# A change to a kernel

A Trainium2 kernel in raw Bass. Each change is traced through the code before it is run; then its result is given, and at the end why.

## The inputs

From the reference program:

~~~python
D_MODEL = 1024
BATCH = 1
SEQ = 1024
DEPTH = 1
D_MIX = D_MODEL
HEAD_DIM = 64
NSA_HEADS = 8
NSA_KV_HEADS = 2
NSA_GROUP = NSA_HEADS // NSA_KV_HEADS
D_NSA = NSA_HEADS * HEAD_DIM
D_KV = NSA_KV_HEADS * HEAD_DIM
D_CONV = D_MIX - D_NSA
CONV_GROUPS = D_CONV // HEAD_DIM
CONV_WIDTH = 3
N_BRANCH = 3
ROPE_THETA = 500000.0
ROT_DIM = HEAD_DIM // 4
CMP_LEN = 32
CMP_STRIDE = 16
CMP_HIDDEN = 2 * HEAD_DIM
SEL_BLOCK = 64
SEL_TOPK = 16
WINDOW = 512
Q_BLOCK = 64
EPS = 1e-6
NEG_INF = -1e30
FORCE_SCORE = 1e9
SPLIT_SIZES = (D_NSA, 6 * D_KV, N_BRANCH * NSA_HEADS, D_NSA, D_CONV, D_CONV, D_CONV, D_CONV)
D_IN = sum(SPLIT_SIZES)
SPLIT_POINTS = tuple(int(v) for v in np.cumsum(SPLIT_SIZES)[:-1])
kernel_name = "hybrid_nsa_shortconv_layer"
_drawn_inputs = setup_inputs
def setup_inputs(seed: int = 0) -> dict:
    key = jax.random.key(seed)
    ks = jax.random.split(key, 17)
    L = DEPTH
    def nrm(k, shape, scale):
        return jax.random.normal(k, shape, jnp.float32) * scale
    f_in = CMP_LEN * HEAD_DIM
    return {
        "x": nrm(ks[0], (BATCH, SEQ, D_MODEL), 1.0),
        "norm_w": 1.0 + nrm(ks[1], (L, D_MODEL), 0.01),
        "w_in": nrm(ks[2], (L, D_MODEL, D_IN), D_MODEL ** -0.5),
        "q_norm_w": 1.0 + nrm(ks[3], (L, HEAD_DIM), 0.01),
        "k_norm_w": 1.0 + nrm(ks[4], (L, N_BRANCH, HEAD_DIM), 0.01),
        "cmp_k_pos": nrm(ks[5], (L, CMP_LEN, HEAD_DIM), 0.02),
        "cmp_k_w1": nrm(ks[6], (L, f_in, CMP_HIDDEN), f_in ** -0.5),
        "cmp_k_b1": nrm(ks[7], (L, CMP_HIDDEN), 0.01),
        "cmp_k_w2": nrm(ks[8], (L, CMP_HIDDEN, HEAD_DIM), CMP_HIDDEN ** -0.5),
        "cmp_v_pos": nrm(ks[9], (L, CMP_LEN, HEAD_DIM), 0.02),
        "cmp_v_w1": nrm(ks[10], (L, f_in, CMP_HIDDEN), f_in ** -0.5),
        "cmp_v_b1": nrm(ks[11], (L, CMP_HIDDEN), 0.01),
        "cmp_v_w2": nrm(ks[12], (L, CMP_HIDDEN, HEAD_DIM), CMP_HIDDEN ** -0.5),
        "conv_w": nrm(ks[13], (L, CONV_WIDTH, D_CONV), CONV_WIDTH ** -0.5),
        "conv_b": nrm(ks[14], (L, D_CONV), 0.01),
        "w_out": nrm(ks[15], (L, D_MIX, D_MODEL), D_MIX ** -0.5),
    }
def setup_inputs(seed=0):
    import zlib
    import numpy as np
    out = dict(_drawn_inputs(seed))
    spreads = {}
    factors = {'norm_w': 6.551,
     'q_norm_w': 64.0,
     'k_norm_w': 64.0,
     'cmp_k_pos': 64.0,
     'cmp_k_b1': 64.0,
     'cmp_v_pos': 64.0,
     'cmp_v_b1': 200.0,
     'conv_b': 200.0,
     'cmp_k_w1': 7.113,
     'cmp_k_w2': 7.083,
     'cmp_v_w1': 6.85,
     'cmp_v_w2': 5.699}
    for name, (base, spread) in spreads.items():
        noise = np.random.default_rng([zlib.crc32(name.encode()), seed]).standard_normal(out[name].shape)
        drawn = base * np.exp(spread * noise) if base else spread * noise
        out[name] = __import__('jax').numpy.asarray(drawn.astype(out[name].dtype))
    for name, factor in factors.items():
        out[name] = (out[name] * factor).astype(out[name].dtype)
    return out
~~~

## The kernel

This version passes the check below. Parts that the changes do not touch are left out, as marked.

~~~python
from contextlib import ExitStack
import numpy as np
import concourse.bass as bass
from concourse import mybir
F32 = mybir.dt.float32
F32R = mybir.dt.float32r
BF16 = mybir.dt.bfloat16
U16 = mybir.dt.uint16
ALU = mybir.AluOpType
ACT = mybir.ActivationFunctionType
AX = mybir.AxisListType
P = 128
SEQ = 1024
DM = 1024
NT = SEQ // P
NK = DM // P
HD = 64
HEADS, GROUPS = 8, 2
GH = HEADS // GROUPS
ROT = 8
CMP_STRIDE, CMP_LEN = 16, 32
CB = SEQ // CMP_STRIDE
# ... lines 23 to 27 left out
ENTRIES = [("q", 0, 512, 0), ("kv", 768, 256, 0), ("kv", 1024, 280, 1), ("kc", 512, 256, 0),
           ("w1", 0, 256, 0), ("z", 1304, 256, 0), ("w1", 1, 256, 1)]
E_Q, E_KV0, E_KV1, E_KC, E_W0, E_Z, E_W1 = range(7)
# ... lines 31 to 45 left out
S_KV, S_CK, S_X, S_ONE, NSTAT = 64, 96, 97, 105, 106
TILES = [("z", 2, 1560), ("z", 3, 1688)]
for t in range(4):
    TILES += [("ch", t, 1816 + P * t), ("cc", t, 2840 + P * t), ("cb", t, 2328 + P * t), ("cz", t, 3352 + P * t)]
NTILES = len(TILES)
NF = 2 * NTILES
# ... lines 52 to 56 left out
P_CW, P_CB, P_B1, P_POS, P_W2, NPAR = 0, 12, 16, 18, 50, 178
# ... lines 58 to 81 left out
def unit_at(k, first, every=8):
    u, rest = divmod(k - first, every)
    return u if rest == 0 and 0 <= u < 8 * NT * 2 // every else None
# ... lines 85 to 87 left out
def output_at(k):
    return unit_at(k, 13)
# ... lines 90 to 103 left out
def side_ends(k, group):
    return [p // 8 for p in side_parts(k, group) if p % 8 == 7]
def step_of(p):
    return next(k for k in range(STEPS) if p < SIDE_AT[2 * k + 2])
# ... lines 108 to 121 left out
OUT_0 = 8 * NF
# ... lines 123 to 132 left out
def mixc_half_at(k):
    for m in range(NT):
        if step_of(OUT_0 + 16 * m - (5 if m else 1)) == k:
            return m
    return None
def mixn_half_at(k):
    for m in range(LAST):
        if step_of(OUT_0 + 16 * m) == k:
# ... lines 141 to 147 stand in the diff
def wout_piece(j):
    n, k = divmod(j, NK)
    return KT_ORDER[k], slice(n * 512, (n + 1) * 512)
# ... lines 151 to 161 left out
def hybrid_layer(nc: bass.Bass, x, xcm, wpack, wside, wout, normw, qnorm, knorm, par, const, maskc, out):
    with ExitStack() as ctx:
        def sb(name, shape, dt=F32, c=ctx):
            return c.enter_context(nc.sbuf_tensor(name, shape, dt))
# ... lines 166 to 168 left out
        kend = sb("kend", [P, GROUPS, P + CB], F32R)
        vcmp = sb("vcmp", [CB, GROUPS, P], F32R)
# ... lines 171 to 173 left out
        prm = sb("prm", [P, NPAR])
# ... lines 175 to 183 left out
        mixc = sb("mixc", [P, 4, SEQ])
# ... lines 185 to 188 left out
        with ExitStack() as c:
            woh = sb("woh", [P, NK, DM], F32R, c)
            wol = sb("wol", [P, NK, DM], F32R, c)
            with ExitStack() as d:
# ... lines 193 to 198 left out
                w2h = sb("w2h", [P, 2, HD], F32R, d)
                w2l = sb("w2l", [P, 2, HD], F32R, d)
# ... lines 201 to 203 left out
                ckr = sb("ckr", [P, 2, HD], F32, d)
                cksq = sb("cksq", [P, HD], F32, d)
# ... lines 206 to 213 left out
            with ExitStack() as d:
# ... lines 215 to 223 left out
                ot = sb("ot", [P, 2, P], F32, d)
                th = sb("th", [P, 512], F32, d)
                with ExitStack() as f:
                    ub = sb("ub", [P, SEQ + 2], F32, f)
                with ExitStack() as f:
                    wor[0], wor[1] = (sb(f"wor{s}", [P, 512], F32, f) for s in (0, 1))
        with ExitStack() as c:
            pj = [c.enter_context(nc.psum_tensor(f"pj{s}", [P, 512], F32)) for s in range(4)]
            xt = [c.enter_context(nc.psum_tensor(f"xt{s}", [P, 512], F32)) for s in range(4)]
        with ExitStack() as c:
            sc = [c.enter_context(nc.psum_tensor(f"sc{s}", [P, 1024], F32)) for s in range(2)]
            tp = [c.enter_context(nc.psum_tensor(f"tp{s}", [P, 512], F32)) for s in range(2)]
            po = c.enter_context(nc.psum_tensor("po", [P, 512], F32))
            pf = c.enter_context(nc.psum_tensor("pf", [P, 512], F32))
        def sem(name):
            return ctx.enter_context(nc.semaphore(name))
        const_in, param_in, normw_in = sem("const_in"), sem("param_in"), sem("normw_in")
        x_in = [sem(f"x_in{s}") for s in range(NK + 1)]
# ... lines 242 to 254 left out
        th_ready, q_normed = sem("th_ready"), sem("q_normed")
        blocks_ready, xch_ready, xcl_ready = sem("blocks_ready"), sem("xch_ready"), sem("xcl_ready")
        hid_done, hid_pre, hid_tanh, hid_act = sem("hid_done"), sem("hid_pre"), sem("hid_tanh"), sem("hid_act")
        hdh_ready, hdl_ready, cmp_done = sem("hdh_ready"), sem("hdl_ready"), sem("cmp_done")
        ck_raw, ck_std, cv_hi, cv_ready = sem("ck_raw"), sem("ck_std"), sem("cv_hi"), sem("cv_ready")
        ck_sum = sem("ck_sum")
        keys_normed, kt_done, kt_hi, kt_ready = sem("keys_normed"), sem("kt_done"), sem("kt_hi"), sem("kt_ready")
# ... lines 262 to 265 left out
        f_done, f_tanh, cz_done = sem("f_done"), sem("f_tanh"), sem("cz_done")
        f_free = [sem(f"f_free{s}") for s in range(2)]
        conv_first, conv_done = sem("conv_first"), sem("conv_done")
        wor_in = [sem(f"wor_in{s}") for s in range(4)]
        woh_ready, wol_ready = sem("woh_ready"), sem("wol_ready")
        qd_ready, qh_ready, kend_ready = sem("qd_ready"), sem("qh_ready"), sem("kend_ready")
# ... lines 272 to 275 left out
        pv_done, ot_copied, o_read, mix_ready = sem("pv_done"), sem("ot_copied"), sem("o_read"), sem("mix_ready")
# ... lines 277 to 285 left out
        hdh, hdl = kend[:, 0, 0:P], kend[:, 1, 0:P]
# ... lines 287 to 289 left out
        qn = qp[:, 8 * 512:16 * 512].rearrange("p (t c) -> p t c", t=NT)
        krows = [mixn[:, 2:4, :].rearrange("p a s -> p (a s)"), stage]
        krows = [v.rearrange("p (t g u d) -> p t g u d", t=NT, g=GROUPS, u=2) for v in krows]
        blocks = [mixn[:, 2 * f:2 * f + 2, :] for f in range(2)]
        xsq = [mixn[:, 0, :], mixn[:, 1, :], mixn[:, 2, :]]
        sums = mixn[:, 0, :]
# ... lines 296 to 301 stand in the diff
        kind_of = [kind for kind, *_ in ENTRIES for _ in range(ITEMS.get(kind, 4))]
        for kind, *_ in ENTRIES:
            for _ in range(ITEMS.get(kind, 4)):
# ... lines 305 to 336 left out
        def half_free(eng, h):
# ... lines 338 to 341 left out
            else:
                eng.wait_ge(f_done, h - 2)
        block = ctx.enter_context(nc.Block())
        @block.sync
        def _(sp):
# ... lines 347 to 356 left out
            for hf in range(2):
                sp.dma_start(xk(0)[:, hf * 512:(hf + 1) * 512], xcm[0:P, hf * 512:(hf + 1) * 512]).then_inc(x_in[NK * hf], 16)
# ... lines 359 to 379 left out
            def output_weights(j):
                k, cols = wout_piece(j)
                if j == 0:
                    sp.wait_ge(conv_done, 4)
# ... lines 384 to 390 left out
            sp.wait_ge(f_done, NF)
# ... lines 392 to 405 left out
        def _(pool):
            chain = 0
            def link(ins):
                nonlocal chain
                chain += 1
                ins.then_inc(pool_chain, 1)
                pool.wait_ge(pool_chain, chain)
# ... lines 413 to 422 left out
            def half_lo(h):
                pool.wait_ge(fh_ready, h + 1)
                nc.gpsimd.tensor_tensor(fl[h % 3][:, :], fraw[h % 2][:, :], fh[h % 3][:, :].bitcast(F32), ALU.subtract)\
                    .then_inc(fl_ready, 1)
# ... lines 427 to 432 stand in the diff
                    ins = nc.gpsimd.tensor_copy(qd[:, :, twice, :], src)
                ins.then_inc(qd_ready, 1)
            def copy_last_keys(u):
# ... lines 436 to 438 left out
                nc.gpsimd.tensor_copy(kend[:, g, 0:P], kst[:, 1, g, i * P:(i + 1) * P].bitcast(F32)).then_inc(kend_ready, 1)
            for e in range(NE):
                entry_weights(e)
# ... lines 442 to 448 stand in the diff
            copy_last_keys(1)
            for k in range(STEPS):
                s = k - 1
                if 0 <= s < NS and s // 4 % 2 == 1:
                    i, _ = UNITS[s // 8]
                    pool.wait_ge(recip_ready, s + 1)
# ... lines 455 to 463 stand in the diff
                    half_lo(h)
                for j in wout_at(k):
                    kt, cols = wout_piece(j)
                    pool.wait_ge(woh_ready, j + 1)
                    nc.gpsimd.tensor_tensor(wol[:, kt, cols], wor[j % 4][:, :], woh[:, kt, cols].bitcast(F32), ALU.subtract)\
                        .then_inc(wol_ready, 1)
                m = mixn_half_at(k)
                if m is not None:
                    pool.wait_ge(msh_ready, 2 * m + 2)
                    nc.gpsimd.tensor_tensor(msl[:, 0:4, :], mixn[:, :, m * P:(m + 1) * P],
                                            msh[:, 0:4, :].bitcast(F32), ALU.subtract).then_inc(msl_ready, 1)
                m = mixc_half_at(k)
                if m is not None:
                    pool.wait_ge(msh_ready, 2 * m + 1)
                    nc.gpsimd.tensor_tensor(msl[:, 4:8, :], mixc[:, :, m * P:(m + 1) * P],
                                            msh[:, 4:8, :].bitcast(F32), ALU.subtract).then_inc(msl_ready, 1)
        @block.scalar
        def _(act):
            A = nc.scalar.activation
            def weights(p):
# ... lines 484 to 490 left out
                nc.scalar.copy(wh[s][:, c:c + w], raw[p % 4][:, 0:w]).then_inc(wh_ready, 1)
            def pieces(e):
                return range(FIRST_PIECE[e], FIRST_PIECE[e + 1])
            def channel_hi(k):
                for hf in range(2 if k == 0 else 1):
                    cols = slice(hf * 512, (hf + 1) * 512) if k == 0 else slice(0, SEQ)
                    act.wait_ge(x_in[k + NK * hf], 16)
                    A(hh[:, k, cols], xk(k)[:, cols], ACT.Copy, scale=nw[:, k:k + 1]).then_inc(hh_ready, 1)
            def channel_sq(k):
                if k >= 3:
                    act.wait_ge(sq_added, k - 2)
                A(xsq[1 + k % 2] if k else sums, xk(k), ACT.Square).then_inc(x_sq, 1)
            def scaled_hi(hf, ks):
                cols = slice(hf * 512, (hf + 1) * 512)
                act.wait_ge(item_done, first_item[E_KV1] + 4 * (hf + 1))
                for k in ks:
                    act.wait_ge(xs_ready, 8 * hf + k + 1)
                    nc.scalar.copy(hh[:, k, cols], xk(k)[:, cols]).then_inc(hs_ready, 1)
            def item(e, m):
                kind, _, _, idx = ENTRIES[e]
                n = first_item[e] + m
                bank = qbank(m) if e == E_Q else pj[n % 4]
                act.wait_ge(item_done, n + 1)
                if kind in ("q", "kv"):
                    tk = (0 if kind == "q" else NT + NT * idx) + m
                    if tk >= 2:
                        act.wait_ge(sq_read, tk - 1)
                    if kind == "q":
                        A(sq[:, tk % 2, :], bank[:, :], ACT.Square).then_inc(sq_ready, 1)
                        nc.scalar.copy(qn[:, m, :], bank[:, :]).then_inc(act_rel, 1)
                    else:
                        if idx == 0 and m == 0:
                            act.wait_ge(r_ready, 1)
                        r = stat[:, 2, S_X + m:S_X + m + 1]
                        A(sq[:, tk % 2, 0:128], bank[:, 0:128], ACT.Square, scale=r).then_inc(sq_ready, 1)
                        A(krows[idx][:, m, :, 0, :], bank[:, 0:128].rearrange("p (g d) -> p g d", g=GROUPS), ACT.Copy, scale=r)
                        A(val[:, idx, m, :, 0:HD], bank[:, 128:256].rearrange("p (g d) -> p g d", g=GROUPS), ACT.Copy,
                          scale=r).then_inc(act_rel, 1)
                elif kind == "kc":
                    f, hf = divmod(m, 2)
                    o, s = (0, 16) if hf == 0 else (496, 0)
                    nc.scalar.copy(blocks[f][0:HD, 0, hf * 512:(hf + 1) * 512], bank[0:HD, :])
                    nc.scalar.copy(blocks[f][HD:P, 0, o:o + 512 - s], bank[0:HD, s:512]).then_inc(act_rel, 1)
                elif kind == "z":
                    if m == 0:
                        act.wait_ge(sq_read, 3 * NT)
                    else:
                        act.wait_ge(dve_rel, releases[n - 1][1])
                    A(sq[:, 0, :], bank[:, :], ACT.Tanh, scale=0.5).then_inc(th_ready, 1)
            def key_hi(n, dst):
                act.wait_ge(kt_done, n + 1)
                nc.scalar.copy(dst, xt[n % 2][:, :]).then_inc(kt_hi, 1)
            def hidden(f):
                act.wait_ge(hid_pre, f + 1)
                A(hid[:, 1], hid[:, 0], ACT.Tanh, scale=0.5).then_inc(hid_tanh, 1)
                act.wait_ge(hid_act, f + 1)
                if f == 1:
                    act.wait_ge(cmp_done, 1)
                A(hdh, hid[:, 2], ACT.Copy, scale=0.5).then_inc(hdh_ready, 1)
            def block_hi(f):
                act.wait_ge(blocks_ready, f + 1)
                if f == 1:
                    act.wait_ge(hid_done, 1)
# ... lines 554 to 561 stand in the diff
                nc.scalar.copy(fh[h % 3][:, :], fraw[h % 2][:, :]).then_inc(fh_ready, 1)
            act.wait_ge(scratch_set, 1)
            A(stat[:, 1, S_ONE:S_ONE + 1], stat[:, 0, S_ONE:S_ONE + 1], ACT.Sqrt)
            def root(lo, count, width, done):
                A(stat[:, 1, lo:lo + count], stat[:, 0, lo:lo + count], ACT.Sqrt, scale=1.0 / width,
# ... lines 567 to 593 left out
            nc.scalar.copy(w2h[:, :, :], prm[:, P_W2:P_W2 + 128].rearrange("p (f d) -> p f d", f=2)).then_inc(w2_hi, 1)
# ... lines 595 to 597 left out
            def queries(u):
# ... lines 599 to 602 left out
                nc.scalar.copy(qh[:, :, :], tp[tpn % 2][:, :].rearrange("p (h q) -> p h q", h=GH)).then_inc(qh_ready, 1)
                tpn += 1
            def keys_hi(first, n0, b):
                for n in (first, first + 1):
                    key_hi(n0 + n, kst[:, b, n // 2, (n % 2) * 512:(n % 2 + 1) * 512])
# ... lines 608 to 616 left out
            item(E_KC, 0)
            act.wait_ge(ls_ready, 2 * NK)
            keys_hi(0, 0, 0)
            item(E_KC, 1)
            keys_hi(2, 0, 0)
            block_hi(0)
            item(E_KC, 2)
# ... lines 624 to 656 stand in the diff
                if kind in ("z", "cz"):
                    act.wait_ge(f_done, f + 1)
                    if kind == "cz" and 2 * t + f % 2:
                        act.wait_ge(cz_done, 2 * t + f % 2)
                    if kind == "z" and f >= 1:
                        bank_free(act, f - 1)
                    A(th[:, :], side_bank(f), ACT.Tanh, scale=0.5).then_inc(f_tanh, 1)
                elif kind == "ch":
                    act.wait_ge(f_done, f + 1)
                    nc.scalar.copy(mixc[:, t, cols], side_bank(f)).then_inc(f_free[bank_of(f)], 1)
                elif kind == "cc" and f % 2 == 1:
                    bank_free(act, f - 1)
                    bank_free(act, f)
                    A(mixc[:, t, :], ub[:, 2:2 + SEQ], ACT.Identity, scale=prm[:, P_CW + 3 * t + 2:P_CW + 3 * t + 3],
                      bias=prm[:, P_CB + t:P_CB + t + 1]).then_inc(conv_first, 1)
# ... lines 672 to 687 left out
            def prob_hi(kind):
# ... lines 689 to 693 left out
                nc.scalar.copy(pth[ptn % 2][0:r, :], tp[tpn % 2][0:r, :]).then_inc(pth_ready, 1)
# ... lines 695 to 697 left out
            side(0)
            for k in range(STEPS):
                _, turned = turns_at(k)
                if 1 <= k <= NS:
# ... lines 702 to 710 stand in the diff
                    if u >= 1:
                        act.wait_ge(mix_ready, u)
# ... lines 713 to 718 stand in the diff
                if 0 <= s < NS and s % 4 in ACT_HEADS:
                    act.wait_ge(factor_ready, len(ACT_HEADS) * (s // 4) + ACT_HEADS.index(s % 4) + 1)
                    A(main_probs(s), main_probs(s), ACT.Copy, scale=precip[:, s % 4, 0:1]).then_inc(p_act, 1)
                for f in side_ends(k, 1):
                    if f < NF:
                        side(f)
                for h in halves_at(k):
                    half_hi(h)
# ... lines 727 to 733 stand in the diff
                    act.wait_ge(mix_ready, 2 * m + 2)
                    if m >= 1:
                        act.wait_ge(out_done, 2 * m)
                    nc.scalar.copy(msh[:, 0:4, :], mixn[:, :, m * P:(m + 1) * P]).then_inc(msh_ready, 1)
                if k in LAST_STEPS:
                    g = LAST_STEPS.index(k)
# ... lines 740 to 742 left out
                    nc.scalar.copy(msh[:, 2 * g:2 * g + 2, :], mixn[:, 2 * g:2 * g + 2, LAST * P:]).then_inc(last_hi, 1)
                m = mixc_half_at(k)
                if m is not None:
                    if m == 0:
                        act.wait_ge(f_done, NF)
# ... lines 748 to 750 left out
                    nc.scalar.copy(msh[:, 4:8, :], mixc[:, :, m * P:(m + 1) * P]).then_inc(msh_ready, 1)
# ... lines 752 to 754 left out
        def _(dve):
            V = nc.vector
            chain = 0
            def link(ins):
                nonlocal chain
                chain += 1
                ins.then_inc(dve_chain, 1)
                dve.wait_ge(dve_chain, chain)
# ... lines 763 to 778 left out
            def item(e, m):
                kind, _, _, idx = ENTRIES[e]
                n = first_item[e] + m
                bank = pj[n % 4]
                if kind == "q":
                    dve.wait_ge(sq_ready, m + 1)
                    V.tensor_reduce(stat[:, 0, 8 * m:8 * m + 8], sq[:, m % 2, :].rearrange("p (h d) -> p h d", h=8),
                                    AX.X, ALU.add).then_inc(sq_read, 1)
                    return
                if kind == "kv":
                    tk = NT + NT * idx + m
                    lo = S_KV + 16 * idx + 2 * m
# ... lines 791 to 816 left out
            def channel_lo(k):
                for hf in range(2 if k == 0 else 1):
                    cols = slice(hf * 512, (hf + 1) * 512) if k == 0 else slice(0, SEQ)
                    dve.wait_ge(hh_ready, k + hf + (k > 0) + 1)
                    V.scalar_tensor_tensor(hl[:, k, cols], xk(k)[:, cols], nw[:, k:k + 1], hh[:, k, cols].bitcast(F32),
                                           ALU.mult, ALU.subtract).then_inc(hl_ready, 1)
            def channel_add(k):
# ... lines 824 to 826 left out
                V.tensor_tensor(sums, sums, xsq[1 + k % 2], ALU.add).then_inc(sq_added, 1)
            def rescale(hf, ks):
                cols = slice(hf * 512, (hf + 1) * 512)
                dve.wait_ge(rb_turned, hf + 1)
                for k in ks:
                    V.scalar_tensor_tensor(xk(k)[:, cols], xk(k)[:, cols], nw[:, k:k + 1], xt[2 + hf][:, :],
                                           ALU.mult, ALU.mult).then_inc(xs_ready, 1)
# ... lines 834 to 856 left out
            V.tensor_tensor(rsq, r, r, ALU.mult).then_inc(r_ready, 1)
# ... lines 858 to 868 left out
            V.tensor_tensor(raw_sums, raw_sums, rsq.unsqueeze(2).to_broadcast([P, NT, 8]), ALU.mult).then_inc(q_sums, 1)
            dve.wait_ge(w2_hi, 1)
            V.tensor_tensor(w2l[:, :, :], prm[:, P_W2:P_W2 + 128].rearrange("p (f d) -> p f d", f=2),
                            w2h[:, :, :].bitcast(F32), ALU.subtract).then_inc(w2_ready, 1)
            link(V.tensor_scalar(hnorm[:, 0, :], hnorm[:, 0, :], 0.125, None, ALU.mult))
            tail = hnorm[:, 0:1, 2 * ROT:HD].to_broadcast([P, 3, HD - 2 * ROT])
            link(V.tensor_tensor(hnorm[:, 1:4, 2 * ROT:HD], hnorm[:, 1:4, 2 * ROT:HD], tail, ALU.mult))
            cos = cst[:, C_COS:C_COS + 64].rearrange("p (t r) -> p t r", t=NT)
            sin = cst[:, C_SIN:C_SIN + 64].rearrange("p (t r) -> p t r", t=NT)
            def query_std():
# ... lines 879 to 890 stand in the diff
            def normalise_k(idx):
                inv_std(S_KV + 16 * idx, 16, HD, head_std, 1 + 2 * idx)
                s = stat[:, 2, S_KV + 16 * idx:S_KV + 16 * idx + 16].rearrange("p (t h) -> p t h", t=NT)
                krow = krows[idx]
                v = krow[:, :, :, 0, :]
                tmp = [krow[:, :, :, 1, ROT * k:ROT * (k + 1)] for k in range(4)]
                wide, some = [P, NT, 2, HD], [P, NT, 2, ROT]
# ... lines 898 to 904 left out
            def queries(u):
                nonlocal tpn
                dve.wait_ge(qh_ready, u + 1)
                V.tensor_tensor(ql[:, :, :], tp[tpn % 2][:, :].rearrange("p (h q) -> p h q", h=GH),
                                qh[:, :, :].bitcast(F32), ALU.subtract).then_inc(tp_read, 1)
                tpn += 1
            def keys_lo(first, n0, b):
                for n in (first, first + 1):
                    key_lo(n0 + n, kst[HD:P, b, n // 2, (n % 2) * 512:(n % 2 + 1) * 512])
            def positions(f):
                dve.wait_ge(act_rel, releases[first_item[E_KC] + 2 * f + 1][0])
                dve.wait_ge(dve_rel, releases[first_item[E_KC] + 2 * f + 1][1])
# ... lines 917 to 929 stand in the diff
                dve.wait_ge(hid_done, f + 1)
                link(V.tensor_tensor(hbias[:, f:f + 1], xt[2][:, CB - 1:CB], prm[:, P_B1 + f:P_B1 + f + 1], ALU.add))
                V.tensor_scalar(hid[:, 0], xt[2][:, 0:P], hbias[:, f:f + 1], None, ALU.add).then_inc(hid_pre, 1)
                dve.wait_ge(hid_tanh, f + 1)
                V.scalar_tensor_tensor(hid[:, 2], hid[:, 1], 1.0, hid[:, 0], ALU.add, ALU.mult).then_inc(hid_act, 1)
                dve.wait_ge(hdh_ready, f + 1)
                V.scalar_tensor_tensor(hdl, hid[:, 2], 0.5, hdh.bitcast(F32), ALU.mult, ALU.subtract)\
                    .then_inc(hdl_ready, 1)
            normalise_k(0)
            for m in range(NT):
                item(E_KV1, m)
                if m == 3:
                    query_std()
                if m == 5:
# ... lines 944 to 965 stand in the diff
            link(rope(c, cst[:, C_COSC:C_COSC + ROT], cst[:, C_SINC:C_SINC + ROT], [cktmp[:, k, :] for k in range(4)]))
# ... lines 967 to 989 stand in the diff
                mc = mixc[:, t, cols]
                if kind == "z":
                    dve.wait_ge(f_tanh, f + 1)
                    V.scalar_tensor_tensor(mixn[:, t, cols], th[:, :], 1.0, side_bank(f), ALU.add, ALU.mult)\
                        .then_inc(f_free[bank_of(f)], 1)
                elif kind == "cc":
                    dve.wait_ge(f_done, f + 1)
                    if f % 2 == 0:
                        if t == 0:
                            V.memset(ub[:, 0:2], 0.0)
                        else:
                            dve.wait_ge(conv_done, t)
                    V.tensor_tensor(ub[:, 2 + f % 2 * 512:2 + (f % 2 + 1) * 512], side_bank(f), mc, ALU.mult)\
# ... lines 1003 to 1009 stand in the diff
                    V.scalar_tensor_tensor(th[:, :], th[:, :], 1.0, side_bank(f), ALU.add, ALU.mult)\
# ... lines 1011 to 1022 stand in the diff
                b = w % 2
                main = gate_of(s, 2 if b else 1)
# ... lines 1025 to 1030 left out
                if h in ACT_HEADS:
                    V.tensor_tensor(factor, factor, main, ALU.mult).then_inc(factor_ready, 1)
                else:
                    p = main_probs(s)
                    V.tensor_scalar(p, p, factor, main, ALU.mult, ALU.mult).then_inc(p_dve, 1)
# ... lines 1036 to 1049 left out
            def prob_lo(kind):
# ... lines 1051 to 1053 left out
                V.tensor_tensor(ptl[ptn % 2][0:r, :], tp[tpn % 2][0:r, :], pth[ptn % 2][0:r, :].bitcast(F32),
                                ALU.subtract).then_inc(tp_read, 1)
                tpn += 1
                ptn += 1
            def residual(c):
                dve.wait_ge(out_done, c + 1)
                dve.wait_ge(xo_in[c % 2], 16 * (c // 2 + 1))
                V.tensor_tensor(xo[c % 2][:, :], side_bank(NF + c), xo[c % 2][:, :], ALU.add).then_inc(out_ready, 1)
            queries(0)
            side(0)
            dve.wait_ge(masks_in, 16)
            for k in range(STEPS):
                if k < NS:
                    maxima(k)
# ... lines 1068 to 1087 stand in the diff
                for kind, _ in turned[1:]:
                    prob_lo(kind)
                for f in side_ends(k, 1):
                    if f < NF:
# ... lines 1092 to 1099 stand in the diff
                    V.tensor_tensor(msl[:, 2 * g:2 * g + 2, :], mixn[:, 2 * g:2 * g + 2, LAST * P:],
                                    msh[:, 2 * g:2 * g + 2, :].bitcast(F32), ALU.subtract).then_inc(last_lo, 1)
                if queries_at(k) is not None:
                    queries(queries_at(k))
        @block.tensor
        def _(pe):
            MM = nc.tensor.matmul
            def three(dst, lh, ll, rh, rl, start, stop):
                MM(dst, lh, rh, start=start, stop=False)
                MM(dst, lh, rl, start=False, stop=False)
                return MM(dst, ll, rh, start=False, stop=stop)
            def sums_transposes():
                pe.wait_ge(const_in, 16)
                pe.wait_ge(sq_added, NK - 1)
# ... lines 1114 to 1154 left out
            def item(e, m):
                kind, _, w, _ = ENTRIES[e]
                n = first_item[e] + m
                before = n - 8 if e == E_KV0 and m < 4 else n - 4
                pe.wait_ge(act_rel, releases[before][0])
                if releases[before][1]:
                    pe.wait_ge(dve_rel, releases[before][1])
                bank = pj[n % 4]
                for k in range(NK):
                    if m == 0 and k % 2 == 0:
                        need = FIRST_PIECE[e] - (-(k + 2) * w // piece_width(e))
                        pe.wait_ge(wh_ready, need)
                        pe.wait_ge(wl_ready, need)
                    if e == E_KC and m < 2:
                        pe.wait_ge(hs_ready, 8 * m + k + 1)
                        pe.wait_ge(ls_ready, 8 * m + k + 1)
                    v = SLOT[e]
                    if kind == "kv":
                        s = slice(m * P, (m + 1) * P)
                        c = slice(k * w, (k + 1) * w)
                        ins = three(bank[:, 0:w], hh[:, k, s], hl[:, k, s], wh[v][:, c], wl[v][:, c],
                                    k == 0, k == NK - 1)
                    else:
                        f, hf = divmod(m, 2)
                        s = slice(hf * 512, (hf + 1) * 512)
                        c = slice(k * w + f * P, k * w + (f + 1) * P)
                        ins = three(bank[:, :], wh[v][:, c], wl[v][:, c], hh[:, k, s], hl[:, k, s],
                                    k == 0, k == NK - 1)
                ins.then_inc(item_done, 1)
            def hidden(e, f):
                pe.wait_ge(wh_ready, FIRST_PIECE[e + 1])
                pe.wait_ge(wl_ready, FIRST_PIECE[e + 1])
                pe.wait_ge(xcl_ready, f + 1)
                if f == 1:
                    pe.wait_ge(hid_pre, 1)
                for l in range(CMP_STRIDE):
                    c = slice(l * P, (l + 1) * P)
                    ins = three(xt[2][:, 0:P], wh[SLOT[e]][:, c], wl[SLOT[e]][:, c], xch[:, l, :], xcl[:, l, :],
                                l == 0, l == CMP_STRIDE - 1)
                ins.then_inc(hid_done, 1)
# ... lines 1195 to 1203 stand in the diff
                for n in range(first, last):
                    g, hf = divmod(n, 2)
                    if n0 + n >= 2:
                        pe.wait_ge(kt_ready, n0 + n - 1)
                    for j in range(4):
                        kk = krows[n0 // 4][:, 4 * hf + j, g].rearrange("p u d -> p (u d)")
                        ins = nc.tensor.transpose(xt[(n0 + n) % 2][:, j * P:(j + 1) * P], kk, ident)
                    ins.then_inc(kt_done, 1)
# ... lines 1212 to 1227 left out
            def scores(k):
# ... lines 1229 to 1240 left out
                if w % 2 == 0:
                    o, n = sel_column(i), i + 1
                    first = min(n, 4 - o // P)
# ... lines 1244 to 1252 left out
            def channels(p):
# ... lines 1254 to 1266 left out
                if k == NK - 1:
                    ins.then_inc(f_done, 1)
# ... lines 1269 to 1302 left out
            for m in range(NT):
                item(E_KV1, m)
            for m in range(4):
                item(E_KC, m)
                if m < 2:
# ... lines 1308 to 1325 stand in the diff
            queries(0)
            for p in range(4, SIDE_FIRST):
                channels(p)
# ... lines 1329 to 1332 left out
            def flush():
                nonlocal pending
                if pending is None:
                    return
                n, (kind, j), pt, first, last = pending
# ... lines 1338 to 1345 stand in the diff
                MM(po[:, :], v, ptl[pt % 2][0:r, :], start=False, stop=last).then_inc(pv_done, 1)
            tp_of = {}
            def turn(n, kind, j):
# ... lines 1349 to 1368 left out
            for k in range(STEPS):
                n, turned = turns_at(k)
# ... lines 1371 to 1413 left out
def kernel(x, norm_w, w_in, q_norm_w, k_norm_w, cmp_k_pos, cmp_k_w1, cmp_k_b1, cmp_k_w2,
# ... lines 1415 to 1421 left out
    side = [w3[:, :, col:col + P].reshape(P, -1) for _, _, col in TILES]
# ... lines 1423 to 1425 left out
    ins = {
        "x": a(x)[0], "xcm": a(x)[0].T, "wpack": np.concatenate(packed, 1), "wside": np.concatenate(side, 1), "wout": a(w_out)[0],
        "normw": a(norm_w)[0].reshape(NK, P).T, "qnorm": a(q_norm_w), "knorm": a(k_norm_w)[0], "par": np.concatenate(params, 1),
        "const": constants(), "maskc": mask_constants(),
    }
# ... lines 1431 to 1437 left out
~~~

## The check

Each version is built for the chip and then run in the instruction-level simulator with its race detector on. The run must end, and the outputs must be finite and agree with the reference within bounds. A version can fail by a data race, a semaphore race, a deadlock, NaN or inf, wrong values, a read of memory that it has not written, or a refusal by the build. The simulator fills memory that was never written with NaN and refuses most reads of bytes that still belong to an earlier tile.

## Change 1, to the kernel above

~~~diff
--- before.py
+++ after.py
@@ -141,7 +141,12 @@
             return m
     return None
 CONV_STEPS = [step_of(16 * n + 15) for n in range(NTILES) if TILES[n][0] == "cc"]
-WOUT_STEP = step_of(OUT_0 - 1) + 1
+def conv_pieces_at(k):
+    return [(t, k - c - 1) for t, c in enumerate(CONV_STEPS) if 0 <= k - c - 1 < 4]
+for t, c in enumerate(CONV_STEPS):
+    for hf in range(2):
+        assert step_of(16 * TILES.index(("cb", t, 2328 + P * t)) + 8 * hf + 7) >= c + 2 + 2 * hf
+WOUT_STEP = step_of(OUT_0 - 9) + 1
 LAST_STEPS = (output_step(2 * LAST) + 6, output_step(2 * LAST + 1))
 def wout_at(k):
     return [j for j in range(2 * NK) if WOUT_STEP + j // 2 == k]
@@ -296,6 +301,7 @@
         rb = mixn[:, 1, :].rearrange("p (t c) -> p t c", t=NT)
         xk = lambda k: xlow[:, k, :] if k < 4 else mixc[:, k - 4, :]
         qbank = lambda t: pj[t] if t < 4 else xt[t - 4]
+        cmp_bank = [xt[3][:, 0:HD], xt[2][:, 256:256 + HD]]
         tp_end, pv_end = transposes_until()
         first_item = [sum(items_of(a) for a in range(e)) for e in range(NE + 1)]
         releases, ra, rd = [], 0, 0
@@ -427,6 +433,7 @@
             def copy_queries(u):
                 i, g = UNITS[u]
                 if u >= 1:
+                    pool.wait_ge(q_normed, 2)
                     pool.wait_ge(qh_ready, u)
                 src = qn[:, i, g * 256:(g + 1) * 256].rearrange("p (h d) -> p h d", h=GH)
                 for twice in range(2):
@@ -442,7 +449,7 @@
             for h in range(3):
                 half_lo(h)
             pool.wait_ge(item_done, first_item[E_Z + 1])
-            pool.wait_ge(q_normed, 2)
+            pool.wait_ge(q_normed, 1)
             copy_queries(0)
             pool.wait_ge(kt_ready, 9)
             copy_last_keys(0)
@@ -455,9 +462,10 @@
                     p = cmp_probs(i, s % 4)
                     nc.gpsimd.tensor_scalar(p, p, precip[:, s % 4, 1:2], gate_of(s, 0), ALU.mult, ALU.mult)\
                         .then_inc(cmp_scaled, 1)
-                u = unit_at(k, -6)
+                u = unit_at(k, -5)
                 if u:
                     copy_queries(u)
+                u = unit_at(k, -6)
                 if u is not None and u >= 2:
                     copy_last_keys(u)
                 for h in halves_at(k):
@@ -554,8 +562,7 @@
                 v = blocks[f].rearrange("p g (c l) -> p l g c", l=CMP_STRIDE)
                 o = xch[:, :, :].rearrange("p l (g c) -> p l g c", g=GROUPS)
                 for g in range(GROUPS):
-                    ins = nc.scalar.copy(o[:, :, g], v[:, :, g])
-                ins.then_inc(xch_ready, 1)
+                    nc.scalar.copy(o[:, :, g], v[:, :, g]).then_inc(xch_ready, 1)
             def half_hi(h):
                 act.wait_ge(fraw_in[h % 2], 16 * (h // 2 + 1))
                 half_free(act, h)
@@ -624,33 +631,32 @@
             item(E_KC, 3)
             for p in pieces(E_Z):
                 weights(p)
-            hidden(0)
             for p in pieces(E_W1):
                 weights(p)
+            hidden(0)
+            item(E_Z, 0)
             block_hi(1)
-            item(E_Z, 0)
-            keys_hi(0, 4, 1)
             act.wait_ge(cmp_done, 1)
-            A(cksq[:, :], xt[3][:, 0:HD], ACT.Square).then_inc(ck_raw, 1)
-            nc.scalar.copy(ckr[:, 0, :], xt[3][:, 0:HD]).then_inc(ck_raw, 1)
+            A(cksq[:, :], cmp_bank[0], ACT.Square).then_inc(ck_raw, 1)
+            nc.scalar.copy(ckr[:, 0, :], cmp_bank[0]).then_inc(ck_raw, 1)
             act.wait_ge(ck_sum, 1)
             root(S_CK, 1, HD, ck_std)
+            keys_hi(0, 4, 1)
             item(E_Z, 1)
             keys_hi(2, 4, 1)
+            item(E_Z, 2)
             hidden(1)
+            act.wait_ge(kt_done, 9)
+            nc.scalar.copy(kend[:, :, P:P + CB], xt[0][:, 0:P].rearrange("p (g c) -> p g c", g=GROUPS)).then_inc(kt_hi, 1)
+            for h in range(3):
+                half_hi(h)
+            item(E_Z, 3)
+            act.wait_ge(cmp_done, 2)
+            for g in range(GROUPS):
+                ins = nc.scalar.copy(vcmp[:, g, 0:HD], cmp_bank[1][g * HD:(g + 1) * HD, :])
+            ins.then_inc(cv_hi, 1)
             act.wait_ge(gate_raw, NT)
             A(gate[:, :, :], gate[:, :, :], ACT.Tanh, scale=0.5).then_inc(gate_tanh, 1)
-            half_hi(0)
-            half_hi(1)
-            item(E_Z, 2)
-            act.wait_ge(kt_done, 9)
-            nc.scalar.copy(kend[:, :, P:P + CB], xt[0][:, 0:P].rearrange("p (g c) -> p g c", g=GROUPS)).then_inc(kt_hi, 1)
-            act.wait_ge(cmp_done, 2)
-            for g in range(GROUPS):
-                ins = nc.scalar.copy(vcmp[:, g, 0:HD], xt[3][g * HD:(g + 1) * HD, 0:HD])
-            ins.then_inc(cv_hi, 1)
-            half_hi(2)
-            item(E_Z, 3)
             def side(f):
                 kind, t, _ = TILES[f // 2]
                 cols = slice(f % 2 * 512, (f % 2 + 1) * 512)
@@ -702,9 +708,6 @@
                     exponentials(k - 1)
                 for kind, _ in turned[:1]:
                     prob_hi(kind)
-                for f in side_ends(k, 0):
-                    if f < NF:
-                        side(f)
                 u = output_at(k)
                 if u is not None:
                     act.wait_ge(pv_done, pv_end[2 * u + 1])
@@ -713,6 +716,9 @@
                     o4 = po[:, :].rearrange("p (a b q) -> p a b q", a=2, b=2)
                     nc.scalar.copy(ot[0:HD, :, :], o4[HD:P, :, 0, :])
                     nc.scalar.copy(ot[HD:P, :, :], o4[0:HD, :, 1, :]).then_inc(ot_copied, 1)
+                for f in side_ends(k, 0):
+                    if f < NF:
+                        side(f)
                 for kind, _ in turned[1:]:
                     prob_hi(kind)
                 s = k - 2
@@ -727,7 +733,7 @@
                 for j in wout_at(k):
                     kt, cols = wout_piece(j)
                     act.wait_ge(wor_in[j % 4], 16 * (j // 4 + 1))
-                    act.wait_ge(f_done, NF)
+                    act.wait_ge(f_done, NF - 1 if j < NK else NF)
                     nc.scalar.copy(woh[:, kt, cols], wor[j % 4][:, :]).then_inc(woh_ready, 1)
                 m = mixn_half_at(k)
                 if m is not None:
@@ -879,12 +885,14 @@
                 inv_std(0, 64, HD, head_std, 2)
                 v = stat[:, 2, 0:64].rearrange("p (t h) -> p t h", t=NT)
                 link(V.tensor_tensor(v, v, r.unsqueeze(2).to_broadcast([P, NT, 8]), ALU.mult))
-            def normalise_q(idx):
+            def scale_q(idx):
                 v = qn[:, :, idx * 256:(idx + 1) * 256].rearrange("p t (h d) -> p t h d", h=4)
                 s = stat[:, 2, 0:64].rearrange("p (t h) -> p t h", t=NT)[:, :, 4 * idx:4 * idx + 4]
+                link(V.tensor_tensor(v, v, s.unsqueeze(3).to_broadcast([P, NT, 4, HD]), ALU.mult))
+            def rotate_q(idx):
+                v = qn[:, :, idx * 256:(idx + 1) * 256].rearrange("p t (h d) -> p t h d", h=4)
                 tmp = [qtmp[:, 256 * k:256 * (k + 1)].rearrange("p (t h r) -> p t h r", t=NT, h=4) for k in range(4)]
-                wide, turned, some = [P, NT, 4, HD], [P, NT, 4, 2 * ROT], [P, NT, 4, ROT]
-                link(V.tensor_tensor(v, v, s.unsqueeze(3).to_broadcast(wide), ALU.mult))
+                turned, some = [P, NT, 4, 2 * ROT], [P, NT, 4, ROT]
                 w = hnorm[:, 0, 0:2 * ROT].unsqueeze(1).unsqueeze(1).to_broadcast(turned)
                 link(V.tensor_tensor(v[..., 0:2 * ROT], v[..., 0:2 * ROT], w, ALU.mult))
                 rope(v, cos.unsqueeze(2).to_broadcast(some), sin.unsqueeze(2).to_broadcast(some), tmp).then_inc(q_normed, 1)
@@ -917,13 +925,13 @@
                 V.tensor_copy(blocks[f][:, 0, SEQ - 16:SEQ], prm[:, P_POS + 16 * f:P_POS + 16 * (f + 1)])
                 V.memset(blocks[f][HD:P, 1, SEQ - 16:SEQ], 0.0).then_inc(blocks_ready, 1)
             def block_lo(f):
-                dve.wait_ge(xch_ready, f + 1)
                 if f == 1:
                     dve.wait_ge(hid_done, 1)
                 v = blocks[f].rearrange("p g (c l) -> p l g c", l=CMP_STRIDE)
                 o = xcl[:, :, :].rearrange("p l (g c) -> p l g c", g=GROUPS)
                 hi = xch[:, :, :].rearrange("p l (g c) -> p l g c", g=GROUPS).bitcast(F32)
                 for g in range(GROUPS):
+                    dve.wait_ge(xch_ready, GROUPS * f + g + 1)
                     ins = V.tensor_tensor(o[:, :, g], v[:, :, g], hi[:, :, g], ALU.subtract)
                 ins.then_inc(xcl_ready, 1)
             def hidden(f):
@@ -944,22 +952,23 @@
                     scaled_lo(0)
             scaled_lo(1)
             item(E_KC, 0)
+            scale_q(0)
             keys_lo(0, 0, 0)
             item(E_KC, 1)
             positions(0)
             keys_lo(2, 0, 0)
+            rotate_q(0)
             item(E_KC, 2)
             block_lo(0)
-            normalise_q(0)
             item(E_KC, 3)
             positions(1)
+            hidden(0)
             normalise_k(1)
-            hidden(0)
             item(E_Z, 0)
             block_lo(1)
-            keys_lo(0, 4, 1)
             dve.wait_ge(ck_raw, 2)
             V.tensor_reduce(stat[:, 0, S_CK:S_CK + 1], cksq[:, :], AX.X, ALU.add).then_inc(ck_sum, 1)
+            keys_lo(0, 4, 1)
             inv_std(S_CK, 1, HD, ck_std, 1)
             c = ckr[:, 0, :]
             link(V.scalar_tensor_tensor(c, c, stat[:, 2, S_CK:S_CK + 1], hnorm[:, 1, :], ALU.mult, ALU.mult))
@@ -967,23 +976,22 @@
             V.tensor_copy(ckr[:, 1, :], c).then_inc(keys_normed, 1)
             item(E_Z, 1)
             keys_lo(2, 4, 1)
+            item(E_Z, 2)
             hidden(1)
-            normalise_q(1)
+            dve.wait_ge(kt_hi, 9)
+            low = kend[HD:P, :, P:P + CB]
+            V.tensor_tensor(low, xt[0][HD:P, 0:P].rearrange("p (g c) -> p g c", g=GROUPS), low.bitcast(F32),
+                            ALU.subtract).then_inc(kt_ready, 1)
+            item(E_Z, 3)
+            dve.wait_ge(cv_hi, 1)
+            for g in range(GROUPS):
+                ins = V.tensor_tensor(vcmp[:, g, HD:P], cmp_bank[1][g * HD:(g + 1) * HD, :],
+                                      vcmp[:, g, 0:HD].bitcast(F32), ALU.subtract)
+            ins.then_inc(cv_ready, 1)
             dve.wait_ge(gate_tanh, 1)
             link(V.tensor_scalar(gate[:, :, :], gate[:, :, :], 0.5, 0.5, ALU.mult, ALU.add))
             g0 = gate[:, 0, :].rearrange("p (h b) -> p h b", b=3)[:, :, 0]
             link(V.tensor_scalar(g0, g0, cst[:, C_VALID:C_VALID + 1], None, ALU.mult))
-            item(E_Z, 2)
-            dve.wait_ge(kt_hi, 9)
-            low = kend[HD:P, :, P:P + CB]
-            V.tensor_tensor(low, xt[0][HD:P, 0:P].rearrange("p (g c) -> p g c", g=GROUPS), low.bitcast(F32),
-                            ALU.subtract).then_inc(kt_ready, 1)
-            dve.wait_ge(cv_hi, 1)
-            for g in range(GROUPS):
-                ins = V.tensor_tensor(vcmp[:, g, HD:P], xt[3][g * HD:(g + 1) * HD, 0:HD],
-                                      vcmp[:, g, 0:HD].bitcast(F32), ALU.subtract)
-            ins.then_inc(cv_ready, 1)
-            item(E_Z, 3)
             def side(f):
                 kind, t, _ = TILES[f // 2]
                 cols = slice(f % 2 * 512, (f % 2 + 1) * 512)
@@ -1003,7 +1011,8 @@
                         .then_inc(f_free[bank_of(f)], 1)
                 elif kind == "cb":
                     dve.wait_ge(f_done, f + 1)
-                    dve.wait_ge(conv_done, t + 1)
+                    if f % 2:
+                        dve.wait_ge(conv_done, t + 1)
                     V.tensor_tensor(mc, side_bank(f), mc, ALU.mult).then_inc(f_free[bank_of(f)], 1)
                 elif kind == "cz":
                     dve.wait_ge(f_tanh, 4 + 2 * t + f % 2 + 1)
@@ -1011,12 +1020,17 @@
                         .then_inc(f_free[bank_of(f)], 1)
                     bank_free(dve, f)
                     V.scalar_tensor_tensor(mc, th[:, :], 0.5, mc, ALU.mult, ALU.mult).then_inc(cz_done, 1)
-            def convolve(t):
-                y = mixc[:, t, :]
-                cw = lambda k: prm[:, P_CW + 3 * t + k:P_CW + 3 * t + k + 1]
-                dve.wait_ge(conv_first, t + 1)
-                link(V.scalar_tensor_tensor(y, ub[:, 1:1 + SEQ], cw(1), y, ALU.mult, ALU.add))
-                V.scalar_tensor_tensor(y, ub[:, 0:SEQ], cw(0), y, ALU.mult, ALU.add).then_inc(conv_done, 1)
+            def convolve(t, j):
+                lo, tap = j // 2 * 512, 1 - j % 2
+                y = mixc[:, t, lo:lo + 512]
+                cw = prm[:, P_CW + 3 * t + tap:P_CW + 3 * t + tap + 1]
+                if j == 0:
+                    dve.wait_ge(conv_first, t + 1)
+                ins = V.scalar_tensor_tensor(y, ub[:, tap + lo:tap + lo + 512], cw, y, ALU.mult, ALU.add)
+                if j < 3:
+                    link(ins)
+                else:
+                    ins.then_inc(conv_done, 1)
             def scale(s):
                 w, h = divmod(s, 4)
                 i, g = UNITS[w // 2]
@@ -1068,20 +1082,23 @@
                 _, turned = turns_at(k)
                 for kind, _ in turned[:1]:
                     prob_lo(kind)
+                u = output_at(k)
+                if u is not None:
+                    o4 = po[:, :].rearrange("p (a b q) -> p a b q", a=2, b=2)
+                    dve.wait_ge(ot_copied, u + 1)
+                    V.tensor_tensor(ot[0:HD, :, :], o4[0:HD, :, 0, :], ot[0:HD, :, :], ALU.add)
+                    V.tensor_tensor(ot[HD:P, :, :], o4[HD:P, :, 1, :], ot[HD:P, :, :], ALU.add).then_inc(o_read, 1)
                 if 1 <= k <= NS:
                     scale(k - 1)
+                for t, j in conv_pieces_at(k):
+                    convolve(t, j)
                 for f in side_ends(k, 0):
                     if f < NF:
                         side(f)
                 for c in out_ends(k, 0):
                     residual(c)
-                u = output_at(k)
                 if u is not None:
                     i, g = UNITS[u]
-                    o4 = po[:, :].rearrange("p (a b q) -> p a b q", a=2, b=2)
-                    dve.wait_ge(ot_copied, u + 1)
-                    V.tensor_tensor(ot[0:HD, :, :], o4[0:HD, :, 0, :], ot[0:HD, :, :], ALU.add)
-                    V.tensor_tensor(ot[HD:P, :, :], o4[HD:P, :, 1, :], ot[HD:P, :, :], ALU.add).then_inc(o_read, 1)
                     dve.wait_ge(o_read, u + 1)
                     mx = mixn[:, 2 * g:2 * g + 2, i * P:(i + 1) * P]
                     V.scalar_tensor_tensor(mx, mx, 0.5, ot[:, :, :], ALU.mult, ALU.mult).then_inc(mix_ready, 1)
@@ -1092,8 +1109,10 @@
                         side(f)
                 for c in out_ends(k, 1):
                     residual(c)
-                if k - 1 in CONV_STEPS:
-                    convolve(CONV_STEPS.index(k - 1))
+                if k == 1:
+                    scale_q(1)
+                if k == 2:
+                    rotate_q(1)
                 if k in LAST_STEPS:
                     g = LAST_STEPS.index(k)
                     dve.wait_ge(last_hi, g + 1)
@@ -1195,9 +1214,7 @@
             def compressed(f):
                 pe.wait_ge(hdl_ready, f + 1)
                 pe.wait_ge(w2_ready, 1)
-                if f == 1:
-                    pe.wait_ge(ck_raw, 2)
-                three(xt[3][:, 0:HD], hdh, hdl, w2h[:, f, :], w2l[:, f, :], True, True)\
+                three(cmp_bank[f], hdh, hdl, w2h[:, f, :], w2l[:, f, :], True, True)\
                     .then_inc(cmp_done, 1)
             def key_transposes(first, last, n0, normed):
                 pe.wait_ge(keys_normed, normed)
@@ -1308,18 +1325,18 @@
                     key_transposes(2 * m, 2 * m + 2, 0, 1)
             hidden(E_W0, 0)
             item(E_Z, 0)
-            key_transposes(0, 2, 4, 2)
             compressed(0)
             item(E_Z, 1)
+            key_transposes(0, 2, 4, 2)
+            item(E_Z, 2)
             key_transposes(2, 4, 4, 2)
             hidden(E_W1, 1)
-            item(E_Z, 2)
             pe.wait_ge(keys_normed, 3)
             pe.wait_ge(kt_ready, 7)
             nc.tensor.transpose(xt[0][:, 0:P], ckr[:, :, :].rearrange("p u d -> p (u d)"), ident).then_inc(kt_done, 1)
+            item(E_Z, 3)
             compressed(1)
-            item(E_Z, 3)
-            pe.wait_ge(cv_ready, 1)
+            pe.wait_ge(ck_raw, 2)
             for p in range(4):
                 channels(p)
             pe.wait_ge(kt_ready, 9)
@@ -1338,8 +1355,11 @@
                 pending = None
                 i, g = UNITS[n // 2]
                 pe.wait_ge(tp_read, tp_of[pt])
-                if first and n >= 2:
-                    pe.wait_ge(o_read, n // 2)
+                if first:
+                    if n >= 2:
+                        pe.wait_ge(o_read, n // 2)
+                    else:
+                        pe.wait_ge(cv_ready, 1)
                 v = vcmp[:, g, :] if kind == "c" else val[:, "sw".index(kind), j, g, :]
                 r = CB if kind == "c" else P
                 MM(po[:, :], v, pth[pt % 2][0:r, :], start=first, stop=False)
~~~

### Trace

1. Hunks in order.
 - Step helpers: `conv_pieces_at`, an assert over `cb` halves, `WOUT_STEP` from `OUT_0 - 9`.
 - `cmp_bank = [xt[3][:, 0:HD], xt[2][:, 256:256 + HD]]`: the second compressed product moves to bank xt[2].
 - Pool: `q_normed` wait 1 before unit 0, 2 before u >= 1; query copies move from offset -6 to -5.
 - ACT `block_hi`: `xch_ready` rises per group.
 - ACT tail of the projections: reordered around hidden, E_Z, keys and `vcmp`.
 - ACT step loop: the output copy moves ahead of `side_ends(k, 0)`; `woh` waits `NF - 1` for j < NK.
 - DVE: `normalise_q` splits into `scale_q` and `rotate_q`; group 1 runs at k = 1 and 2. `block_lo` waits per group. Tail reordered.
 - DVE: `cb` waits `conv_done` only for odd f; `convolve` runs in four pieces; the output addition moves earlier.
 - PE: `compressed` uses `cmp_bank` and loses its `ck_raw` wait; E_Z items and transposes move; `item(E_Z, 3)` now precedes `compressed(1)`; `cv_ready` moves into `flush`, and `ck_raw` 2 precedes `channels`.

2. Convolution pieces. For lo 0, j = 0 (tap 1) and j = 1 (tap 0) add `ub[1:513]` and `ub[0:512]` to `mixc[:, t, 0:512]`; j = 2 and 3 do columns 512 to 1023 with `ub[513:1025]` and `ub[512:1024]`. Together the old sums. Pieces run at c+1 to c+4. The assert puts the `cb` halves at steps at least c+2 and c+4, and `convolve` precedes `side` within a DVE step. Pieces 0 to 2 carry `link`, so the unguarded even `cb` half reads completed sums; piece 3 raises `conv_done`, which the odd half awaits. The next t's `ub` write comes later and waits `conv_done` t. This closes.

3. Block halves. `xch_ready` now reaches 2 for f = 0 and 4 for f = 1. DVE waits `GROUPS * f + g + 1`: 1, 2, 3, 4. One engine increments, in FIFO order. The counts match.

4. New PSUM placement. Does the `start=True` of `compressed(1)` in xt[2] harm `hidden(1)`? The Trainium skill's PSUM page says first_mm clears bits of the whole 2 KiB bank, not data. `hidden(1)` has completed its accumulation, and DVE has finished its reads of `xt[2][:, 0:P]` before `hdl_ready` reaches 2, which `compressed` awaits. The columns 256 to 319 do not overlap 0 to 127. No loss here.

5. xt[2] lies third among the xt banks, and by the allocation order po takes the same position in the second set (sc 4 banks, tp 2, po, pf). The first PV now waits `cv_ready` 1, and `cv_ready` follows DVE's read of `cmp_bank[1]`. xt[3] matches pf; `ck_raw` 2 covers both ACT reads of `cmp_bank[0]` before `channels`. `side_bank` itself is left out.

6. Deadlock in the tail? PE runs hidden(0), Z0, compressed(0), Z1, keys 4 and 5, Z2, keys 6 and 7, hidden(1), the ckr transpose, Z3, compressed(1). ACT hidden(0) precedes ACT Z0, so `hdl_ready` 1 arrives. ACT waits `cmp_done` 1, then `ck_sum`; DVE gives `ck_sum` before `keys_lo(0, 4, 1)`. `keys_hi(0, 4, 1)` needs `kt_done` 5 and 6, for which PE needs `keys_normed` 2, raised by `normalise_k(1)` before DVE Z0. Keys 6 and 7 need `kt_ready` 5 and 6, given by that `keys_lo`. The ckr transpose needs `keys_normed` 3 and `kt_ready` 7, both available without its result. No cycle appears in these lines.

7. Removed order: compressed(1) used to precede Z3. What depended on that? The operands are `hdh, hdl = kend[:, 0, 0:P], kend[:, 1, 0:P]`, so the hidden activations occupy kend columns 0 to 127 of both groups. Pool's `copy_last_keys` writes exactly there: `nc.gpsimd.tensor_copy(kend[:, g, 0:P], kst[:, 1, g, i * P:(i + 1) * P].bitcast(F32))`.

8. Pool waits before that write: `pool.wait_ge(item_done, first_item[E_Z + 1])`, `q_normed` 1, `copy_queries(0)` (no `qh_ready` wait for u = 0), and `kt_ready` 9.
 - Before the change, `item_done` for Z3 came from a matmul issued after compressed(1). The tensor page says MATMULs complete in program order, so that wait proved that compressed(1) had read hdh and hdl.
 - Now Z3 is issued ahead of compressed(1). Its count says nothing about the later matmuls.

9. Does `kt_ready` 9 cover it instead? It is DVE's subtraction on `xt[0]`, after `kt_hi` 9, after ACT's copy, after `kt_done` 9 from the ckr transpose. PE issues that transpose before Z3, so the chain ends earlier still. DVE places `hidden(1)` before it, so hdh and hdl have been written, but nothing in the chain includes their PE read. `q_normed` 1 comes from `rotate_q(0)`, far earlier. The signal that would prove the read, `cmp_done` 2, is awaited only by ACT in the printed lines.

10. Timeline: Z3 finishes, Pool passes `item_done`, does the query copies and starts writing `kend[:, 0, 0:P]`; PE meanwhile issues the three matmuls of compressed(1) with hdh and hdl as stationary operands. Usually PE would win by time, yet the read and write stay unordered. `copy_last_keys(1)` touches hdl the same way if its unit is group 1. Lines 436 to 438 of that helper are left out; nothing printed shows a wait on `cmp_done` there, and the earlier order gave it no need of one.

11. Remaining places. `scale_q(1)` and `rotate_q(1)` write qn columns 256 to 511 while unit 0's copy, if group 0, reads 0 to 255; unit 1 is copied at k = 3 after `q_normed` 2. The home of `qtmp` is left out. For `woh`, pieces j < NK write columns 0 to 511, and the last side half is the second-half one, consistent with `NF - 1`. The earlier output copy in ACT and DVE depends on the left-out PE step loop.

12. Weighing: the kend overlap is a write after read across Pool and PE whose only ordering signal was moved ahead of the read. It exists on every schedule for a detector that follows semaphores, and it is met before the step loop. Wrong values would be possible only if Pool won. The forecast is a data race on kend between `copy_last_keys(0)` and `compressed(1)`.

Verdict before the run: it fails with a data race (chance of passing: 9 in 100).

### Result

The version failed with a data race.

~~~text
RaceCondition: Single-core race (core 0)
WRITE(kend) without proper synchronization with prior op READ(kend) which is PE instruction #918, but this WRITE is only synchronized with PE instructions through #916.
Prior Instruction I-5281 :  PE Matmult out=[dt.float32@xt2_set+256:[[512, 128], [1, 64]]] in=[dt.float32r@w2l_set+64:[[128, 128], [1, 64]], dt.float32r@kend_set:[[384, 128], [1, 128]]] start_tensor_calc=False stop_tensor_calc=False tile_size=(128, 128) tile_position=(0, 0) 
Current Instruction I-405 :  PL TensorCopy wait:S[kt_ready]>=9 out=[dt.float32r@kend_set:[[384, 128], [1, 128]]] in=[dt.float32@kst_set+2048:[[4096, 128], [1, 128]]]  update:S[kend_ready]++1
~~~

## Trying a fix

Steps 8 to 10 found this. PE #918 is the middle matmul of `compressed(1)`, reading `hdh` at `kend_set`; `I-405` is Pool's group 0 write in `copy_last_keys(0)`, synchronized only through #916. Pool needs `cmp_done` 2, placed where its E_Z wait formerly covered every later copy.

~~~diff
--- before.py
+++ after.py
@@ -450,4 +450,5 @@
                 half_lo(h)
             pool.wait_ge(item_done, first_item[E_Z + 1])
+            pool.wait_ge(cmp_done, 2)
             pool.wait_ge(q_normed, 1)
             copy_queries(0)
~~~

`cmp_done` reaches 2 only when the last matmul of `compressed(1)` completes, so both `hdh` and `hdl` have been read before Pool writes `kend`. Only two increments exist, and the printed inputs of that product need nothing that Pool does after this wait, so no deadlock appears. The remaining risk is a second fault behind this one: `qtmp` used at k = 2, the side banks, or the earlier output copy, all resting partly on left-out lines. Chance of passing: 77 in 100.

The patched version passed the check.

The run confirms that the wait for `cmp_done` 2 removes the reported race and that no second fault stops the check; the patched version was not run on a chip. It cures the fault and keeps the new PE order. It gives up overlap of `copy_queries(0)` with `compressed(1)`, which the printed `kend` hazard does not need: the wait could stand directly before `copy_last_keys(0)`.

## Why change 1 failed

Engines run in parallel and only semaphores order them, as the Trainium skill's architecture page says. Before the change two signals protected the read: `item_done` for the last E_Z item, whose matmuls came after `compressed(1)`, and `fh_ready` 3 in `half_lo(2)`, because ACT's `half_hi(2)` followed its wait for `cmp_done` 2. The change removed both: PE now issues the last E_Z item before `compressed(1)`, and ACT now runs `half_hi(2)` before its wait for `cmp_done` 2. On a chip the order is equally absent: if Pool won, keys would replace hidden activations and the values would be wrong (not run).

The trace in hindsight. The forecast was right, for the right cause. Steps 7 to 9 decided it: the alias of `hdh` and `hdl` with `kend`, the `item_done` wait that no longer covers `compressed(1)`, and the `kt_ready` 9 chain that ends earlier. Step 12 is false where it calls the moved wait the "only ordering signal": `fh_ready` 3 was the other. Step 8's list of Pool's waits leaves out those in `half_lo`, but after the change they no longer cover the read, so the forecast stands.

Step 10 took unit 0 as group 0, since the line that sets `g` is left out; the message's offset 0 in `kend_set` confirms it. Its `hdl` suspicion for unit 1 stays likely, and the added wait covers that too. The doubts of step 5 about `side_bank` and of step 11 about `qtmp` and the step loop rested on left-out lines. The patched version keeps the changed lines and passes in the simulator, which settles nothing about the chip.

To carry over. When a change moves an instruction ahead of another instruction or ahead of a wait on the same engine, list each wait elsewhere on the moved instruction's semaphore. Check which reads and writes, aliased buffers included, that signal used to cover, whether by the overtaken instructions or through the overtaken wait, and whether another signal still covers them.
